# Two-layer hybrid-mixer trunk with dense and mixture-of-experts feed-forward layers

A Trainium2 kernel in Tile, and a series of changes to it. Each change is traced through the code, then its result is given.

Each of two layers runs a mixer (differential attention, grouped attention and a Fourier-domain long convolution) on float32 data split into high and low float32r parts; a dense feed-forward layer follows the first mixer, and routing to eight experts follows the last. The experts are sorted by load into ranks, and `COLS` gives each rank blocks of 128, 64 or 32 token columns. `drive` walks rounds of weight blocks: raw weights come by DMA into `RAW` slots, blocks for "B" units are also split into `whi` and `wlo`, and the PE runs `dense` or `few` products into the `mbank` rings. Callbacks in `due` turn activations, run `finish` and `scatter` results into `acc`; `Final` is made near the end and completes the output with the last rank. The scheduler derives semaphores and slot waits from the accesses, while `tc.manual_schedule` keeps the PE in code order inside `drive`.

## The inputs

The reference program's inputs, by name, type and shape:

~~~text
x: float32 [1, 256, 1024]
c: float32 [1, 1024]
ctx: float32 [1, 256, 1024]
c_ctx: float32 [1024]
w_ada: float32 [2, 1024, 6144]
b_ada: float32 [2, 6144]
g_mix: float32 [2, 1024]
g_ffn: float32 [2, 1024]
w_in: float32 [2, 1024, 2304]
w_out: float32 [2, 1024, 1024]
hy_conv_w: float32 [2, 3, 768]
hy_conv_b: float32 [2, 768]
hy_w1: float32 [2, 33, 64]
hy_b1: float32 [2, 64]
hy_w2: float32 [2, 64, 64]
hy_b2: float32 [2, 64]
hy_w3: float32 [2, 64, 512]
hy_freq: float32 [2, 64]
hy_skip: float32 [2, 256]
diff_lq1: float32 [2, 32]
diff_lk1: float32 [2, 32]
diff_lq2: float32 [2, 32]
diff_lk2: float32 [2, 32]
diff_subln: float32 [2, 64]
gqa_qnorm: float32 [2, 64]
gqa_knorm: float32 [2, 64]
ffn_wg: float32 [1, 1024, 2816]
ffn_wu: float32 [1, 1024, 2816]
ffn_wd: float32 [1, 2816, 1024]
moe_router: float32 [1, 1024, 8]
moe_wg: float32 [1, 8, 1024, 3584]
moe_wu: float32 [1, 8, 1024, 3584]
moe_wd: float32 [1, 8, 3584, 1024]
g_final: float32 [1024]
~~~

## The kernel

This version passes the check below. Parts that the changes do not touch are left out, as marked.

~~~python
import math
from contextlib import ExitStack
import numpy as np
import concourse.bass as bass
import concourse.tile as tile
from concourse import mybir
from concourse._compat import with_exitstack
F32 = mybir.dt.float32
F32R = mybir.dt.float32r
I32 = mybir.dt.int32
AF = mybir.ActivationFunctionType
OP = mybir.AluOpType
AX = mybir.AxisListType
PSUM = bass.MemoryType.PSUM
D = 1024
KC = D // 128
SEQ = 256
DEPTH = 2
HY = 256
DFF = 2816
NE = 8
DFFE = 3584
EPS = 1e-6
DH, DQK, DV = 4, 32, 64
GH, GKV, GD = 8, 2, 64
OFF_DQ, OFF_DK, OFF_DV, OFF_GQ, OFF_GK = 768, 1024, 1280, 1536, 2048
R_CW, R_CB, R_SKIP, R_SUB, R_B1, R_B2, R_FREQ, R_GM, R_GF, R_BA = 0, 18, 24, 26, 27, 28, 29, 30, 38, 46
R_ALL = 94
MAGIC = 12582912.0
TWO_PI_HI = 6.28125
TWO_PI_MID = float(np.float32(2 * math.pi - 6.28125))
TWO_PI_LO = float(np.float32(2 * math.pi - 6.28125 - np.float64(np.float32(2 * math.pi - 6.28125))))
PI_SAFE = 3.1415925
CAPS = [192, 160, 96, 96, 64, 64, 64, 32]
COLS = [(0, 0, 0, "B"), (128, 1, 0, "B"), (256, 0, 128, "A"), (320, 4, 0, "A"), (384, 5, 0, "A"), (448, 6, 0, "A"),
        (512, 1, 128, "C"), (544, 2, 0, "C"), (576, 2, 32, "C"), (608, 2, 64, "C"), (640, 3, 0, "C"), (672, 3, 32, "C"),
        (704, 3, 64, "C"), (736, 7, 0, "C")]
WIDE = {"B": 128, "A": 64, "C": 32}
RAW = 14
UPS = [(0, 1024), (1024, 1024), (2048, 1024), (3072, 512)]
@with_exitstack
def trunk(ctx: ExitStack, tc: tile.TileContext, I, out, dbg=None):
    nc = tc.nc
    V, S, G, PE = nc.vector, nc.scalar, nc.gpsimd, nc.tensor
    def show(name, ap):
        if dbg is not None and name in dbg:
            nc.sync.dma_start(dbg[name], ap)
    def show4(name, aps):
        if dbg is not None and name in dbg:
            for t, ap in enumerate(aps):
                nc.sync.dma_start(dbg[name][:, t], ap)
    dr = ctx.enter_context(tc.tile_pool(name="spill", bufs=1, space=bass.MemoryType.DRAM))
    kq = ctx.enter_context(tc.tile_pool(name="keep", bufs=1))
    pa = ExitStack()
    kp = pa.enter_context(tc.tile_pool(name="consts", bufs=1))
    psum = pa.enter_context(tc.tile_pool(name="psum", bufs=2, space=PSUM))
    def bank(group, dt=F32):
        return psum.tile([128, 512], dt, name="ps" + group, tag=group, bufs=4 if group == "a" else 2)
    def run(g):
        for _ in g:
            pass
    def merge(*streams):
        done = [0] * len(streams)
        while True:
            left = [(done[j] / n, j) for j, (_, n) in enumerate(streams) if done[j] < n]
            if not left:
                break
            j = min(left)[1]
            next(streams[j][0], None)
            done[j] += 1
        for g, _ in streams:
            run(g)
    def chain(*gens):
        for g in gens:
            yield from g
    def fr(ap):
        return ap.bitcast(F32)
    rows = kp.tile([128, 2, 128], F32, name="rows")
    S.dma_start(rows, I["p_rows"].rearrange("l r c -> r l c"))
    kc1 = kp.tile([128, 386], F32, name="kc1")
    S.dma_start(kc1, I["k_one"])
    sel = kc1[:, 128:386]
    ident = kq.tile([128, 128], F32, name="ident")
    V.tensor_copy(ident, kc1[:, 0:128])
    identr = kq.tile([128, 128], F32R, name="identr")
    V.tensor_copy(identr, kc1[:, 0:128])
    nhalf = kq.tile([128, 16], F32, name="nhalf")
    V.memset(nhalf, -0.5)
    cst = kp.tile([128, KC, 32], F32, name="cst")
    V.memset(cst, 0.0)
    rT, gn, lam = [], [], []
    for i in range(DEPTH):
        rT.append(kp.tile([128, 128], F32, name=f"rT{i}"))
# ... lines 94 to 98 left out
    vecs = kp.tile([128, 2, 256], F32, name="vecs")
    rope = kp.tile([128, 2, 192], F32, name="rope")
    def head_params():
        nc.sync.dma_start(vecs, I["p_vecs"].rearrange("(o l) c -> o l c", o=1).to_broadcast([128, 2, 256]))
        nc.sync.dma_start(rope, I["k_rope"].rearrange("(t p) c -> p t c", p=128))
        for i in range(DEPTH):
            V.tensor_scalar(vecs[:, i, 0:64], vecs[:, i, 0:64], -GD ** -0.5, None, op0=OP.mult)
            gn.append(vecs[:, i, 0:128].rearrange("p (a d) -> p a d", a=2))
            lam.append(kp.tile([128, 1], F32, name=f"lam{i}"))
            ls = kp.tile([128, 2], F32, name="ls", bufs=2)
# ... lines 109 to 114 left out
    C4 = [kp.tile([128, 2, 2, 256], F32R, name=f"c4{j}") for j in range(2)]
    Hf = [None, None]
    def filters():
        with tc.tile_pool(name="flt", bufs=1) as fp:
            feat = fp.tile([33, 256], F32, name="feat")
            nc.sync.dma_start(feat, I["k_feat"])
            w1 = fp.tile([33, 2, 64], F32, name="w1")
            nc.sync.dma_start(w1, I["hy_w1"].rearrange("l k n -> k l n"))
            w2 = fp.tile([128, 128], F32, name="w2")
            V.memset(w2, 0.0)
            w3 = fp.tile([128, 512], F32, name="w3")
# ... lines 126 to 129 left out
            dec = fp.tile([128, 2, 512], F32, name="dec")
            nc.sync.dma_start(dec, I["k_dec"].rearrange("(t p) c -> p t c", p=128))
            dft = []
            for j in range(4):
                raw = wk.tile([128, 2, 256], F32, name="dftraw", tag="t2k", bufs=4)
                nc.sync.dma_start(raw, I["k_dft"][j].rearrange("(t p) k -> p t k", p=128))
                t = C4[j] if j < 2 else fp.tile([128, 2, 2, 256], F32R, name=f"dft{j}")
# ... lines 137 to 141 left out
            for w, r in ((w1.rearrange("k l n -> k (l n)"), R_B1), (w2, R_B2)):
                ps = bank("s")
                PE.matmul(ps[:, 0:256], w, a, start=True, stop=True)
                y = fp.tile([128, 256], F32, name="y", tag="hh")
                k = fp.tile([128, 256], F32, name="k", tag="hl")
# ... lines 147 to 153 left out
                a = fp.tile([128, 256], F32, name="a")
                S.activation(a, y, AF.Sin)
                yield
            for i in range(DEPTH):
                o = slice(64 * i, 64 * i + 64)
                hd = []
                for t in range(2):
                    ps = bank("s")
                    PE.matmul(ps, a[o, 128 * t:128 * t + 128], w3[o], start=True, stop=True)
                    hd.append(fp.tile([128, 512], F32, name="hd", tag="hd", bufs=2))
                    V.tensor_mul(hd[t], ps, dec[:, t])
                    yield
                Hf[i] = dr.tile([128, 2, 2, 256], F32, name=f"hf{i}")
                for j in range(2):
                    hs = fp.tile([128, 2, 256], F32, name="hs", tag="hs", bufs=2)
# ... lines 169 to 173 left out
                    hh = fp.tile([128, 2, 256], F32R, name="hh", tag="hh")
                    hl = fp.tile([128, 2, 256], F32R, name="hl", tag="hl")
# ... lines 176 to 178 left out
                    hf = fp.tile([128, 2, 256], F32, name="hf", tag="hs", bufs=2)
# ... lines 180 to 189 left out
    wp = pa.enter_context(tc.tile_pool(name="w", bufs=2))
    wk = pa.enter_context(tc.tile_pool(name="wk", bufs=2))
    up = pa.enter_context(tc.tile_pool(name="up", bufs=1))
    def wraw(src, a, b, pool=None, bufs=3):
        raw = (pool or wp).tile([128, a, b], F32, name="raw", tag="raw", bufs=bufs)
        nc.sync.dma_start(raw, src)
        return raw
    def wload(src, a, b, raw=None):
        raw = wraw(src, a, b) if raw is None else raw
        hi = wp.tile([128, a, b], F32R, name="whi", tag="whi")
        lo = wp.tile([128, a, b], F32R, name="wlo", tag="wlo")
# ... lines 201 to 203 left out
    def rows_k(w, c0, n, k0=0, k1=KC):
        return w[128 * k0:128 * k1, c0:c0 + n].rearrange("(k p) n -> p k n", p=128)
    def mm3(ps, l, r, first, last):
        PE.matmul(ps, l[0], r[0], start=first, stop=False)
        PE.matmul(ps, l[0], r[1], start=False, stop=False)
        PE.matmul(ps, l[1], r[0], start=False, stop=last)
    held, ada_tag = {}, ["t"]
    def ada_part(i, v, *pool, hbs=(0, 1)):
        if (i, v) not in held:
            held[i, v] = wk.tile([128, D], F32, name="adp", tag="adp", bufs=2)
# ... lines 214 to 225 left out
    def ada_cols(i, v, r=None, *pool, hbs=(0, 1)):
# ... lines 227 to 232 left out
        if 0 in hbs:
            cols[i, v] = kp.tile([128, KC, 2], F32, name=f"col{i}{v}")
# ... lines 235 to 252 left out
    def ada_sum(i, v, n, then, *args):
        acc = [wk.tile([128, D], F32, name="acc", tag="aTl" if s else "aTh") for s in range(n)]
        for k in range(KC):
            for hb in range(2):
                sl = slice(512 * hb, 512 * hb + 512)
                raw = wk.tile([128, 512], F32, name="raw", tag="t2k", bufs=4)
# ... lines 259 to 269 left out
    def sum_cols(i, v, acc, ones, r=None):
# ... lines 271 to 276 left out
        cols[i, v] = kp.tile([128, KC, n], F32, name=f"col{i}{v}")
# ... lines 278 to 283 left out
    def sum_rows(i, v, acc, ones, dst):
        for hb in range(2):
            sl = slice(512 * hb, 512 * hb + 512)
            row = wk.tile([1, 512], F32, name="brow", tag="t2k", bufs=4)
# ... lines 288 to 293 left out
    def load_x(s):
        xs = [wk.tile([128, D], F32, name="xn", tag="aTl" if s else "aTh") for _ in range(2)]
        for t in range(2):
            nc.sync.dma_start(xs[t], I["ctx" if s else "x"][0, 128 * t:128 * t + 128])
        return xs
    def normed(H, s, xs=None):
        ss = wk.tile([128, 2, 2], F32, name="ss", tag="ss", bufs=2)
        rs = wk.tile([128, 2], F32, name="rs", tag="rs", bufs=2)
        if xs is None:
            srcs = H[2 * s:2 * s + 2]
            xs = [wk.tile([128, D], F32, name="xn", tag="aTl" if s else "aTh") for _ in range(2)]
        else:
            srcs = xs
        for hb in range(2):
            for t in range(2):
                sq = wk.tile([128, 512], F32, name="sq", tag="e", bufs=5)
# ... lines 310 to 323 left out
    def modulate(s, ps, k2, col_a, col_b, uh, ul):
        tk = slice(256 * s, 256 * s + 256)
        u = wk.tile([128, 2, 256], F32, name="u", tag="t2k", bufs=4)
# ... lines 327 to 332 left out
    def norm_T(col_a, col_b, uh, ul, xss):
        for s, xs in enumerate(xss):
            for k2 in range(KC // 2):
                modulate(s, turn_x(xs, k2), k2, col_a, col_b, uh, ul)
    def xblock(u, w, c0, n, tiles, take, pst=None, done=0):
        uh, ul = u
        kc = 1024 // n
        pst = pst or {}
        for k0 in range(done, KC, kc):
            hi, lo = wload(rows_k(w, c0, n, k0, k0 + kc), kc, n)
            for t, a, b in tiles:
                if k0 == 0:
                    pst[t] = bank("a")
                tk = slice(128 * t, 128 * t + 128)
                for k in range(kc):
                    mm3(pst[t][:, 0:b - a], (uh[:, k0 + k, tk], ul[:, k0 + k, tk]),
                        (hi[:, k, a:b], lo[:, k, a:b]), k0 + k == 0, k0 + k == KC - 1)
                if k0 + kc == KC:
                    take(t, pst[t])
            yield
    cosd, sind = rope[:, :, 0:32], rope[:, :, 32:64]
    cosg, sing = rope[:, :, 64:128], rope[:, :, 128:192]
    def rope_apply(src, nm, half, c, s, tag):
        w = 2 * half
        t1 = wk.tile([128, nm, w], F32, name="t1", tag=tag, bufs=2)
        t2 = wk.tile([128, nm, w], F32, name="t2", tag=tag + "b", bufs=1)
# ... lines 359 to 364 left out
    evac_n = [0]
    def evac(dst, src):
        evac_n[0] += 1
        if evac_n[0] % 2:
            S.activation(dst, src, AF.Copy)
        else:
            V.tensor_copy(dst, src)
    def softmax_block(ps, n, e, ssum):
        nm = wk.tile([128, 1], F32, name="nm", tag="nm", bufs=4)
        V.tensor_reduce(nm, ps[:, 0:n], axis=AX.X, op=OP.min)
        S.activation(e[:, 0:n], ps[:, 0:n], AF.Exp, bias=nm, scale=-1.0, accum_out=ssum)
    pair = {}
    def half_of(tag):
        if tag in pair:
            return pair.pop(tag)
        t = wk.tile([128, 2, 4, 128], F32, name="two", tag=tag, bufs=2)
        pair[tag] = t[:, 1]
        return t[:, 0]
    def to_keys(a, nk):
        ps = bank("t")
        for c in range(nk):
            PE.transpose(ps[:, 128 * c:128 * c + 128], a[:, 128 * c:128 * c + 128], ident)
        at = half_of("aTh")
        evac(at[:, 0:nk], ps[:, 0:128 * nk].rearrange("p (c q) -> p c q", q=128))
        return at
    blocks = [0]
    def etile():
        blocks[0] += 1
        if blocks[0] % 9 < 5:
            return wk.tile([128, 512], F32, name="e", tag="e", bufs=5)
        return half_of("aTl").rearrange("p c q -> p (c q)")
    def staged(units, lags, *stages):
        for n in range(len(units) + lags[-1]):
            for j, f in reversed(list(zip(lags, stages))):
                if 0 <= n - j < len(units):
                    f(*units[n - j])
            yield
    def keys_of(s):
        return (0, 4) if s == 0 else (2, 2)
    def mixer(i, u, streams, pools, begun, first, extra):
# ... lines 405 to 408 left out
        def take_dqk(t, ps):
# ... lines 410 to 414 left out
            st = wk.tile([128, 16, 3, 32], F32R, name="st", tag="st", bufs=1)
# ... lines 416 to 430 left out
        def take_dv(t, ps):
            evac(dv[:, t], ps[:, 0:256])
        dqk = xblock(u, w, OFF_DQ, 512, [(t, 0 if t < nq else 256, 512) for t in range(4)], take_dqk, begun, 4 if begun else 0)
        ap_ = pools("mix")
        qT = ap_.tile([96, 8, ntok], F32R, name="qT", tag="X1")
        kT = ap_.tile([96, 8, 512], F32R, name="kT", tag="X2")
        dv = ap_.tile([128, 4, 256], F32, name="dv", tag="vh")
# ... lines 438 to 440 left out
        od = ap_l.tile([128, 2 * streams, 256], F32, name="od", tag="od")
        E, SM, AT, PV = {}, {}, {}, {}
        def values(ps, h, at, v, kt0, nk):
            for c in range(nk):
                PE.matmul(ps[:, 64 * h:64 * h + 64], at[:, c], v[:, kt0 + c], start=(c == 0), stop=(c == nk - 1))
        def d_scores(s, qt, h):
            kt0, nk = keys_of(s)
            n, q0 = 128 * nk, 256 * s + 128 * qt
            if h == 0:
                SM[s, qt] = wk.tile([128, 2, DH], F32, name="sm", tag="sm", bufs=2)
# ... lines 451 to 459 left out
        def d_weights(s, qt, h):
            n = 128 * keys_of(s)[1]
            es, sm = E.pop((s, qt, h)), SM[s, qt]
            r = wk.tile([128, 1], F32, name="smr", tag="smr", bufs=2)
# ... lines 464 to 467 left out
        def d_turn(s, qt, h):
            AT[s, qt, h] = to_keys(E.pop((s, qt, h)), keys_of(s)[1])
        def d_values(s, qt, h):
# ... lines 471 to 474 left out
            if h == DH - 1:
                sm = SM[s, qt][:, 0]
                V.reciprocal(sm, sm)
                V.tensor_mul(od[:, 2 * s + qt].rearrange("p (h d) -> p h d", d=DV),
                             ps[:, 0:256].rearrange("p (h d) -> p h d", d=DV),
                             sm[:, :, None].to_broadcast([128, DH, DV]))
        d_units = [(s, qt, h) for s in range(streams) for qt in range(2) for h in range(DH)]
        d_attn = staged(d_units, (0, 1, 2, 3), d_scores, d_weights, d_turn, d_values)
        keys = (ap_l if streams == 2 else hp).tile([128, 2, GKV, 512], F32R, name="keys",
                                                   tag="keys" if streams == 2 else "H1")
        kg, kgl = keys[:, 0], keys[0:64, 1]
        gv = ap_l.tile([128, 4, GKV * GD], F32, name="gv", tag="gv")
        gt_ = [None, None]
        qg = []
        for j in range(2):
            tab = wk.tile([128, 2, 2, GD], F32, name="tab", tag=f"tab{j}", bufs=1)
# ... lines 491 to 497 left out
        def head_norm(src, nh, t, j):
            sq = wk.tile([128, nh, GD], F32, name="hsq", tag="t2k", bufs=4)
            ss = wk.tile([128, nh], F32, name="hss", tag=f"hss{j}", bufs=2)
            rs = wk.tile([128, nh], F32, name="hrs", tag=f"hrs{j}", bufs=2)
            S.activation(sq, src, AF.Square)
            V.reduce_sum(ss, sq, axis=AX.X)
            V.tensor_scalar(ss, ss, 1.0 / GD, EPS, op0=OP.mult, op1=OP.add)
            G.tensor_tensor(rs, ss, nhalf[:, 0:nh], op=OP.pow)
            if t < 2:
                r = rope_apply(src, nh, 32, gt_[j][:, 0, t], gt_[j][:, 1, t], "rp")
            else:
                r = wk.tile([128, nh, GD], F32, name="r", tag="rp", bufs=2)
                V.tensor_mul(r, src, gn[i][:, j, None, :].to_broadcast([128, nh, GD]))
            V.tensor_mul(r, r, rs[:, :, None].to_broadcast([128, nh, GD]))
            return r
        def take_gq(g):
            def take(t, ps):
                r = head_norm(ps[:, 0:256].rearrange("p (h d) -> p h d", d=GD), 4, t, 0)
                st = wk.tile([128, 4, 2, GD], F32R, name="gst", tag="e", bufs=5)
                S.activation(st[:, :, 0], r, AF.Copy)
                V.tensor_sub(st[:, :, 1], r, fr(st[:, :, 0]))
                sf = st.rearrange("p h a d -> p h (a d)")
                ps = bank("t", F32R)
                for m in range(4):
                    PE.transpose(ps[:, 128 * m:128 * m + 128], sf[:, m], identr)
                evac(qg[0][:, 4 * g:4 * g + 4, 128 * t:128 * t + 128], fr(ps).rearrange("p (m q) -> p m q", q=128))
            return take
        def take_gkv(t, ps):
            r = head_norm(ps[:, 0:128].rearrange("p (h d) -> p h d", d=GD), GKV, t, 1)
            st = wk.tile([128, 6, GD], F32R, name="kst", tag="kst", bufs=2)
            s2 = st[:, 0:4].rearrange("p (h a) d -> p h a d", a=2)
            S.activation(s2, r[:, :, None, :].to_broadcast([128, GKV, 2, GD]), AF.Copy)
            V.tensor_sub(st[:, 4:6], r, fr(s2[:, :, 0]))
            ps2 = bank("t", F32R)
            for m in range(2):
                PE.transpose(ps2[:, 128 * m:128 * m + 128], st[:, 2 * m:2 * m + 2].rearrange("p a d -> p (a d)"),
                             identr)
                PE.transpose(ps2[0:64, 256 + 128 * m:384 + 128 * m], st[:, 4 + m], identr)
            tk = slice(128 * t, 128 * t + 128)
            evac(kg[:, :, tk], fr(ps2[:, 0:256]).rearrange("p (m q) -> p m q", q=128))
            evac(kgl[:, :, tk], fr(ps2[0:64, 256:512]).rearrange("p (m q) -> p m q", q=128))
            evac(gv[:, t], ps[:, 128:256])
        run(xblock(u, w, OFF_GK, 256, [(t, 0, 256) for t in range(4)], take_gkv))
        x0 = ap_l.tile([128, 2, ntok], F32, name="x0", tag="x0")
        vv = ap_l.tile([128, 2, ntok], F32, name="vv", tag="vv")
# ... lines 543 to 552 left out
        def hy_blocks():
            for grp in (2, 1, 0):
                pst = [bank("a") for _ in range(2)]
                for k0 in (0, 4):
                    hi, lo = wload(rows_k(w, 256 * grp, 256, k0, k0 + 4), 4, 256)
                    for j in range(2):
                        cs = slice(128 * j, 128 * j + 128)
                        for k in range(4):
                            mm3(pst[j][:, 0:ntok], (hi[:, k, cs], lo[:, k, cs]),
                                (u[0][:, k0 + k, 0:ntok], u[1][:, k0 + k, 0:ntok]), k0 + k == 0, k0 + k == KC - 1)
                    if k0 == 0:
                        yield
                for j in range(2):
                    ps = pst[j][:, 0:ntok]
                    if grp == 2:
                        short_conv(4 + j, ps, vv[:, j])
                    elif grp == 1:
                        x1 = wk.tile([128, 512], F32, name="x1", tag="t2k", bufs=4)
                        short_conv(2 + j, ps, x1[:, 0:ntok])
                        V.tensor_mul(vv[:, j], vv[:, j], x1[:, 0:ntok])
                    else:
                        short_conv(j, ps, x0[:, j])
                yield
        ada_tag[0] = "a"
        merge((d_attn, len(d_units) + 3), (hy_blocks(), 6), *extra[0:1])
        qg.append(ap_.tile([128, GH, ntok], F32R, name="qg", tag="X1"))
        for g in range(2):
            run(xblock(u, w, OFF_GQ + 256 * g, 256, [(t, 0, 256) for t in range(nq)], take_gq(g)))
        yh = up.tile([128, KC, ntok], F32R, name="yh", tag="uh")
        yl = up.tile([128, KC, ntok], F32R, name="yl", tag="ul")
        def split_y(c, src):
            S.activation(yh[:, c], src, AF.Copy)
            V.tensor_sub(yl[:, c], src, fr(yh[:, c]))
        def g_scores(s, qt, h):
            kt0, nk = keys_of(s)
            n, q0, g = 128 * nk, 256 * s + 128 * qt, h // 4
            keys = slice(128 * kt0, 128 * kt0 + n)
            if h == 0:
                SM[s, qt] = wk.tile([128, GH], F32, name="sm1", tag="sm", bufs=2)
            ps = bank("s")
            PE.matmul(ps[:, 0:n], qg[0][:, h, q0:q0 + 128], kg[:, g, keys], start=True, stop=False)
            PE.matmul(ps[:, 0:n], qg[0][0:64, h, q0:q0 + 128], kgl[:, g, keys], start=False, stop=True)
            e = etile()
            softmax_block(ps, n, e, SM[s, qt][:, h:h + 1])
            E[s, qt, h] = e
        def g_turn(s, qt, h):
            AT[s, qt, h] = to_keys(E.pop((s, qt, h)), keys_of(s)[1])
        def g_values(s, qt, h):
            if h == 0:
                PV[s, qt] = bank("a")
            g = h // 4
            values(PV[s, qt], h, AT.pop((s, qt, h)), gv[:, :, GD * g:GD * g + GD], *keys_of(s))
        def g_finish(s, qt, h):
            if h < GH - 1:
                return
            sm, ps = SM[s, qt], PV.pop((s, qt))
            V.reciprocal(sm, sm)
            o = wk.tile([128, 512], F32, name="go", tag="t2k", bufs=4)
            V.tensor_mul(o.rearrange("p (h d) -> p h d", d=GD), ps.rearrange("p (h d) -> p h d", d=GD),
                         sm[:, :, None].to_broadcast([128, GH, GD]))
            ps = bank("a")
            for c in range(4):
                PE.transpose(ps[:, 128 * c:128 * c + 128], o[:, 128 * c:128 * c + 128], ident)
            p3 = ps.rearrange("p (c q) -> p c q", q=128)
            q0 = 256 * s + 128 * qt
            S.activation(yh[:, 4:8, q0:q0 + 128], p3, AF.Copy)
            V.tensor_sub(yl[:, 4:8, q0:q0 + 128], p3, fr(yh[:, 4:8, q0:q0 + 128]))
        g_units = [(s, qt, h) for s in range(streams) for qt in range(2) for h in range(GH)]
        g_attn = staged(g_units, (0, 2, 4, 5), g_scores, g_turn, g_values, g_finish)
        hfs = ap_.tile([128, 2, 2, 256], F32, name="hfs", tag="vh")
        G.dma_start(hfs, Hf[i])
        def hy_conv():
            vt = [p.tile([128, 2, streams, 256], F32R, name=f"vt{a}", tag=t)
# ... lines 626 to 636 left out
            Y = ap_.tile([128, 2, 2, 2, ntok], F32R, name="Y", tag="X2")
            for kt in range(2):
# ... lines 639 to 648 left out
                for o, (a, b) in enumerate(((hr, hi_), (hi_, hr))):
                    t = [wk.tile([128, streams, 256], F32, name="pt", tag="t2k", bufs=4) for _ in range(2)]
# ... lines 651 to 660 left out
            for ct in range(2):
# ... lines 662 to 668 left out
                yt = wk.tile([128, 512], F32, name="yt", tag="t2k", bufs=4)
# ... lines 670 to 674 left out
        def diff_norm():
            on = wk.tile([128, 4, 256], F32, name="on", tag="st", bufs=1)
            for t in range(nq):
                p3 = od[:, t].rearrange("p (h d) -> p h d", d=64)
                sq = wk.tile([128, DH, 64], F32, name="dsq", tag="t2k", bufs=4)
                ss = wk.tile([128, DH], F32, name="dss", tag="dss", bufs=2)
                rs = wk.tile([128, DH], F32, name="drs", tag="drs", bufs=2)
# ... lines 682 to 688 left out
            for c in range(2):
# ... lines 690 to 692 left out
                yt = wk.tile([128, 512], F32, name="yt", tag="t2k", bufs=4)
# ... lines 694 to 717 left out
    def residual(ps, t, hb, gate, H):
        sl = slice(512 * hb, 512 * hb + 512)
        tmp = wk.tile([128, 512], F32, name="tmp", tag="t2k", bufs=4)
        V.tensor_mul(tmp, ps, gate[:, sl])
        V.tensor_add(H[t][:, sl], H[t][:, sl], tmp)
    def dense_ffn(u, gate, H, ap_):
        FT = DFF // 128
        half = FT // 2
        for fh in range(2):
            hh = ap_.tile([128, half, 512], F32R, name="hh", tag="hh")
            hl = ap_.tile([128, half, 512], F32R, name="hl", tag="hl")
            for f0 in range(0, half, 2):
# ... lines 730 to 743 left out
                for j in range(nf):
                    pg, pu = pst[j]
                    sg = wk.tile([128, 512], F32, name="sg", tag="t2k", bufs=4)
# ... lines 747 to 765 left out
    def new_u():
        uh = up.tile([128, KC, 512], F32R, name="uh", tag="uh")
        ul = up.tile([128, KC, 512], F32R, name="ul", tag="ul")
        return uh, ul
    def gates(i, v, n, pool):
        gts = [pool.tile([128, D], F32, name="gt", tag=f"gt{s}") for s in range(n)]
        ada_rows(i, v, gts)
        return gts
    AP = 8
    def begin():
        pst = {t: bank("a") for t in range(4)}
        def products(ts, ws):
            for t in ts:
                tk = slice(128 * t, 128 * t + 128)
                for k in range(4):
                    hi, lo = [x[:, k % 2] for x in ws[k // 2]]
                    mm3(pst[t], (u[0][:, k, tk], u[1][:, k, tk]), (hi, lo), k == 0, False)
        ET = mybir.EngineType
        with tc.tile_pool(name="start", bufs=1) as stp, tc.manual_schedule(
                engines={ET.PE, ET.Activation, ET.DVE, ET.SP}):
            def ada(v, hb):
                run(ada_cols(0, v, R_GM if v else None, stp, 8, hbs=(hb,)))
            def mod(s, ps, k2):
                modulate(s, ps, k2, cols[0, 1], cols[0, 0], *u)
# ... lines 790 to 812 left out
    H = hp = None
    for i in range(DEPTH):
# ... lines 815 to 822 left out
        with ExitStack() as mx:
            def pools(name):
                return mx.enter_context(tc.tile_pool(name=f"{name}{i}", bufs=1))
# ... lines 826 to 828 left out
        if H is None:
            hp = ctx.enter_context(tc.tile_pool(name="res", bufs=1, side="right"))
            H = []
            for j, nm in enumerate(("x", "ctx")):
                h = hp.tile([128, 2, D], F32, name="H", tag=f"H{j}")
                S.dma_start(h, I[nm].rearrange("o (t p) d -> p (o t) d", p=128))
                H += [h[:, 0], h[:, 1]]
        with tc.tile_pool(name=f"prj{i}", bufs=1) as gp:
# ... lines 837 to 839 left out
        if not last:
            u = new_u()
            norm_T(cols[i, 4], cols[i, 3], *u, [normed(H, s) for s in range(2)])
            with tc.tile_pool(name="ffn", bufs=1) as fp:
                gt = [fp.tile([128, D], F32, name="gt", tag=f"gt{s}") for s in range(n)]
                for v in (2, 5):
                    held[i + 1, v] = wk.tile([128, D], F32, name="adp", tag="adp", bufs=2)
                ones = fp.tile([128, 128], F32, name="ones")
# ... lines 848 to 858 left out
    ud = [dr.tile([128, KC, 256], F32, name=f"ud{a}") for a in range(2)]
    hd = dr.tile([128, 2, D], F32, name="hd")
# ... lines 861 to 864 left out
    mr = ctx.enter_context(tc.tile_pool(name="moer", bufs=1, side="right"))
    gtf = mr.tile([128, D], F32, name="gtf")
    with tc.tile_pool(name="route", bufs=1) as rp:
        krow = rp.tile([128, 392], F32, name="krow")
# ... lines 869 to 874 left out
        ones = rp.tile([128, 128], F32, name="ones")
        V.memset(ones, 1.0)
        tri = rp.tile([128, 128], F32, name="tri")
        S.dma_start(tri, I["k_tri"])
        rw = rp.tile([128, KC, NE], F32, name="rw")
        S.dma_start(rw, I["moe_router"][0].rearrange("(k p) e -> p k e", p=128))
        rws = rp.tile([128, KC, 2, NE], F32R, name="rws")
# ... lines 882 to 888 left out
        lt = rp.tile([16, 256], F32, name="lt")
# ... lines 890 to 893 left out
        lp = rp.tile([128, 2, 2, NE], F32, name="lp")
        V.tensor_copy(lp.rearrange("p t a e -> p (t a e)"), ps[:, 0:32])
        lg = rp.tile([128, 2, NE], F32, name="lg")
        V.tensor_add(lg, lp[:, :, 0], lp[:, :, 1])
        S.activation(gtf, held.pop((i, 5)), AF.Copy)
        utok = [mr.tile([128, 2, D], F32R, name="utok", tag="hA", bufs=2), hp.tile([128, 2, D], F32R, name="utok", tag="H1")]
# ... lines 900 to 906 left out
        def place(val, n, name):
# ... lines 908 to 910 left out
            gt1 = rp.tile(sh, F32, name=name + "_gt")
            eq1 = rp.tile(sh, F32, name=name + "_eq")
            pl = rp.tile([128, n, NE], F32, name=name + "_pl")
# ... lines 914 to 919 left out
        mask = rp.tile([128, 2, NE], F32, name="mask")
        V.tensor_scalar(mask, place(lg, 2, "l"), 2.0, None, op0=OP.is_lt)
        lm = rp.tile([128, 2], F32, name="lm")
        V.reduce_max(lm, lg, axis=AX.X)
        ge = rp.tile([128, 2, NE], F32, name="ge")
# ... lines 925 to 927 left out
        gs = rp.tile([128, 2], F32, name="gsum")
        V.reduce_sum(gs, ge, axis=AX.X)
        V.reciprocal(gs, gs)
        gates_e = mr.tile([128, 2, NE], F32, name="gates_e")
# ... lines 932 to 938 left out
        cnt = rp.tile([128, 1, NE], F32, name="cnt")
        V.tensor_copy(cnt[:, 0], pc[:, 0:8])
        pos = rp.tile([128, 2, NE], F32, name="pos")
        V.scalar_tensor_tensor(pos, mask, -1000.0, pc[:, 8:24].rearrange("p (t e) -> p t e", e=8), op0=OP.mult,
                               op1=OP.add)
        perm = rp.tile([128, NE, NE], F32, name="perm")
        V.tensor_tensor(perm, place(cnt, 1, "c")[:, 0, None, :].to_broadcast([128, NE, NE]), rr, op=OP.is_equal)
        def permuted(val, n, dst):
            sh = [128, n, NE, NE]
            tmp = rp.tile(sh, F32, name="ptmp", bufs=2)
            V.tensor_mul(tmp, val[:, :, None, :].to_broadcast(sh), perm[:, None].to_broadcast(sh))
            V.reduce_sum(dst, tmp, axis=AX.X)
        cs = rp.tile([128, 1, NE], F32, name="cs")
        permuted(cnt, 1, cs)
        ov = rp.tile([128, NE], F32, name="ov")
        V.tensor_tensor(ov, cs[:, 0], capr, op=OP.is_gt)
        ctl = rp.tile([128, 9], F32, name="ctl")
        V.reduce_sum(ctl[:, 8:9], ov, axis=AX.X)
        et = rp.tile([128, NE, NE], F32, name="et")
        V.tensor_mul(et, perm, ee)
        V.reduce_sum(ctl[:, 0:8], et, axis=AX.X)
        ctli = mr.tile([128, 9], I32, name="ctli")
        V.tensor_copy(ctli, ctl)
        posr = rp.tile([128, 2, NE], F32, name="posr")
        permuted(pos, 2, posr)
        gates_r = mr.tile([128, 2, NE], F32, name="gates_r")
        permuted(gates_e, 2, gates_r)
        pick = mr.tile([128, 2, 768], F32R, name="pick")
# ... lines 967 to 974 left out
    def ex(r):
        if r not in ids:
            v = nc.values_load(ctli[0:1, r:r + 1], engines=[mybir.EngineType.SP], min_val=0, max_val=NE - 1)
            ids[r] = bass.ds(v, 1)
        return ids[r]
    pm = ctx.enter_context(ExitStack())
    rawp = pm.enter_context(tc.tile_pool(name="raws", bufs=RAW))
    mp = pm.enter_context(tc.tile_pool(name="moe", bufs=1))
    mps = pm.enter_context(tc.tile_pool(name="mps", bufs=4, space=PSUM))
    def mbank(tag, dt=F32):
        return mps.tile([128, 512], dt, name="m" + tag, tag=tag, bufs={"b": 3, "a": 3, "q": 2}[tag])
    def load_raw(src, a, b):
        raw = rawp.tile([128, a, b], F32, name="raw", tag="raw")
        nc.sync.dma_start(raw, src)
        return raw
    newest = [None]
    def split_w(raw, a, b):
        hi = mp.tile([128, a, b], F32R, name="whi", tag="whi", bufs=3)
        lo = mp.tile([128, a, b], F32R, name="wlo", tag="wlo", bufs=3)
        S.activation(hi, raw, AF.Copy)
        newest[0] = V.tensor_sub(lo, raw, fr(hi))
        return hi, lo
    def mload(src, a, b):
        return split_w(load_raw(src, a, b), a, b)
    def wblock(w, e, r0, nr, c0, ncol):
        src = w[0][e, r0:r0 + nr, c0:c0 + ncol]
        return src.rearrange("o (k p) n -> p (o k) n", p=128)
    WG, WU, WD = I["moe_wg"], I["moe_wu"], I["moe_wd"]
    NF = DFFE // 128
# ... lines 1004 to 1012 left out
    now, due = [0], {}
    def after(n, fn, *args):
        due.setdefault(now[0] + n, []).append((fn, args))
    def drive(rounds):
        flat = [(n, s) for n, rnd in enumerate(rounds) for s in rnd]
        raws, tiles, ahead = {}, {}, [0, 0]
        def load(upto):
            while ahead[0] < min(upto, len(flat)):
                raws[ahead[0]] = load_raw(flat[ahead[0]][1][1](), *flat[ahead[0]][1][2])
                ahead[0] += 1
        def split(rnd):
            while ahead[1] < len(flat) and flat[ahead[1]][0] <= rnd:
                s = flat[ahead[1]][1]
                load(ahead[1] + 1)
                raw = raws.pop(ahead[1])
                tiles[ahead[1]] = (raw,) + (split_w(raw, *s[2]) if s[3] else ())
                ahead[1] += 1
        load(RAW)
        first_tokens()
        split(0)
        n = 0
        with tc.manual_schedule(engines={mybir.EngineType.PE}):
            for r, rnd in enumerate(rounds):
                split(r + 1)
                for i, s in enumerate(rnd):
                    if s[3]:
                        s[3](tiles[n + i])
                for i, s in enumerate(rnd):
                    if s[4]:
                        s[4](tiles[n + i])
                    tiles.pop(n + i)
                n += len(rnd)
                load(n + RAW)
                for fn, args in due.pop(now[0], []):
                    fn(*args)
                now[0] += 1
                if r == len(rounds) - 3:
                    fin.append(Final())
            while due:
                now[0] = min(due)
                for fn, args in due.pop(now[0]):
                    fn(*args)
    def beside(main, others, tail):
        out, j, n = [], 0, len(main) // 2
        for i in range(n):
            upto = (i + 1) * (len(others) - tail) // n
            out.append(main[2 * i:2 * i + 2] + others[j:upto])
            j = upto
        while j < len(others):
            out.append(others[j:j + 4])
            j += 4
        return out
    def weave(*streams):
        out, done = [], [0] * len(streams)
        total = [sum(map(len, g)) * (1 if i else 0.8) for i, g in enumerate(streams)]
        while any(streams):
            j = min((done[j] / total[j], j) for j in range(len(streams)) if streams[j])[1]
            g = streams[j].pop(0)
            done[j] += len(g)
            out += g
        return out
    def gather(c0, n, dst):
        for k in range(KC):
# ... lines 1076 to 1081 left out
            if len(dst) > 1:
                for j, x in enumerate(dst):
                    evac(x[:, k], ps.rearrange("p (a s) -> p a s", a=2)[:, :, 128 * j:128 * j + 128])
            else:
                evac(dst[0][:, k], ps[:, 0:n])
    def mm_few(o, n, xs_, w, first, last):
        for j, x in enumerate(xs_):
            s = x.shape[1]
            for h in range(128 // s):
                PE.matmul(o[s * h:s * h + s, n * j:n * j + n], x, w[:, n * h:n * h + n], start=first and j == 0, stop=last,
                          tile_position=(0, s * h), skip_group_check=True)
    def products(r, dense, few, load, shape):
        fns = [fn if any((u[0] == "B") == (fn is dense) for u in units[r]) else None for fn in (dense, few)]
        return r, load, shape, *fns
    def up(r, fb):
# ... lines 1097 to 1100 left out
        def step(j, k0):
            first, last = k0 == 0, k0 + kn == KC
            def dense(wt):
                u = units[r][0]
                if first:
                    bk[u] = [mbank(ring) for _ in range(width // 512)]
                x, o = xs[u], bk[u]
                for i in range(kn):
                    k = k0 + i
                    for h, oh in enumerate(o):
                        cs = slice(512 * h, 512 * h + 512)
                        mm3(oh, (x[:, k, 0], x[:, k, 1]), (wt[1][:, i, cs], wt[2][:, i, cs]), first and i == 0,
                            last and i == kn - 1)
                if last:
                    activate(u, r, fb, j, o)
            def few(wt):
                for u in units[r]:
                    if u[0] != "B":
                        if first:
                            bk[u] = [mbank(ring)]
                        for i in range(kn):
                            mm_few(bk[u][0], width * WIDE[u[0]] // 128, [x[:, k0 + i] for x in xs[u]], wt[0][:, i],
                                   first and i == 0, last and i == kn - 1)
                        if last:
                            activate(u, r, fb, j, bk[u])
            return products(r, dense, few, lambda: wblock((WG, WU)[j], ex(r), 128 * k0, 128 * kn, c0, width),
                            (kn, width))
        return [[step(j, k0) for j in range(2) for k0 in range(0, KC, kn)]]
    def activate(u, r, fb, j, o):
        w = UPS[fb][1] * WIDE[u[0]] // 128 * (len(u) - 1)
        if j == 0:
            n = 8 * WIDE[u[0]] * (len(u) - 1)
            half[u] = mp.tile([128, n], F32, name="sg", tag={1024: "big", 512: "sgA", 256: "sgC"}[n],
# ... lines 1134 to 1143 left out
    def turn(u, r, fb, h, s):
# ... lines 1145 to 1150 left out
        for j in range(m):
            q4 = q[:, 128 * n * j:128 * n * j + 128 * n].rearrange("p (c s) -> p c s", s=128)
            if u[0] == "B":
                if h == 0:
                    hB[r, fb] = mp.tile([128, UPS[fb][1] // 128, 128], F32, name="hB", tag="hB" if fb < 3 else "hB3",
                                        bufs=3 if fb < 3 else 1)
                evac(hB[r, fb][:, 4 * h:4 * h + n], q4)
            else:
                if fb == 0 and j == 0:
                    hF[u] = mr.tile([128, NF, m, w], F32, name="hF", tag="hA" if m * w == 64 else "hC",
# ... lines 1161 to 1163 left out
    def down(r):
        o, cut = {}, {}
        ring = "b" if units[r][0][0] == "B" else "a"
        def step(f):
            first, last = f == 0, f == NF - 1
            def dense(wt):
                u = units[r][0]
                if first:
                    o[u] = [mbank(ring) for _ in range(2)]
                fb, c = divmod(f, 8)
                if f % 2 == 0:
                    s = mp.tile([128, 2, 2, 128], F32R, name="stB", tag="stB", bufs=2)
                    src = hB[r, fb][:, c:c + 2]
                    S.activation(s[:, 0], src, AF.Copy)
                    V.tensor_sub(s[:, 1], src, fr(s[:, 0]))
                    cut[0] = s
                s = cut[0]
                for h, oh in enumerate(o[u]):
                    cs = slice(512 * h, 512 * h + 512)
                    mm3(oh, (s[:, 0, f % 2], s[:, 1, f % 2]), (wt[1][:, 0, cs], wt[2][:, 0, cs]), first, last)
                if last:
                    take(u, o[u])
            def few(wt):
                for u in units[r]:
                    if u[0] != "B":
                        if first:
                            o[u] = [mbank(ring)]
                        mm_few(o[u][0], 8 * WIDE[u[0]], [hF[u][:, f, j] for j in range(len(u) - 1)], wt[0][:, 0],
                               first, last)
                        if last:
                            take(u, o[u])
                if last:
                    after(0, finish, r)
            return products(r, dense, few, lambda: wblock(WD, ex(r), 128 * f, 128, 0, D), (1, D))
        return [[step(f) for f in range(NF)]]
    ys = {}
    def take(u, o):
        ys[u] = []
        n = min(512, 8 * WIDE[u[0]] * (len(u) - 1))
        for ob in o:
            tag = "big" if u[0] == "B" else "yA" if n == 512 else "yC"
            y = mp.tile([128, 2, n], F32R, name="y" + u[0], tag=tag, bufs=1 if tag == "yA" else 2)
            S.activation(y[:, 0], ob[:, 0:n], AF.Copy)
            V.tensor_sub(y[:, 1], ob[:, 0:n], fr(y[:, 0]))
            ys[u].append(y)
    def finish(r):
        pt = {}
        for u in units[r]:
            w = WIDE[u[0]]
            for j, c0 in enumerate(u[1:]):
                if u[0] == "B":
                    pds = [pick[:, t, c0:c0 + 128] for t in range(2)]
                else:
                    g = 128 // w
                    pd = mp.tile([128, 2, g, w], F32R, name="pd", tag="pt")
# ... lines 1219 to 1221 left out
                for t in range(2):
                    PE.transpose(q[:, 128 * t:128 * t + 128], pds[t], identr)
                p = mp.tile([128, 2, 128], F32R, name="pt" + u[0], tag="ptF", bufs=6)
                evac(p, fr(q[:, 0:256]).rearrange("p (t s) -> p t s", s=128))
                pt[u, j] = p
        n = 256 if any(u[0] == "C" for u in units[r]) else 512
        for j, (c0, t) in enumerate((c0, t) for c0 in range(0, D, n) for t in range(2)):
            after(1 + j // 2, scatter, r, t, c0, n, pt)
    fin = []
    def scatter(r, t, c0, n, pt):
        o = mbank("q")[:, 0:n]
        ops = []
        for u in units[r]:
            w = WIDE[u[0]]
            for j in range(len(u) - 1):
                for a in range(2):
                    if u[0] == "B":
                        ops.append((pt[u, j][:, t], ys[u][c0 // 512][:, a, c0 % 512:c0 % 512 + n]))
                    else:
                        q, i = divmod(c0, 8 * w)
                        i += 8 * w * j
                        ops.append((pt[u, j][w * q:w * q + w, t], ys[u][0][w * q:w * q + w, a, i:i + n]))
        for j, (l, m) in enumerate(ops):
            PE.matmul(o, l, m, start=(j == 0), stop=(j == len(ops) - 1))
        sl = acc[0][:, t, c0:c0 + n]
        g = gates_r[:, t, r:r + 1]
        if not fin:
            V.scalar_tensor_tensor(sl, o, g, sl, op0=OP.mult, op1=OP.add)
        else:
            with tc.issue_after(newest[0].ins):
                V.scalar_tensor_tensor(sl, o, g, gtf[:, c0:c0 + n], op0=OP.mult, op1=OP.mult)
                fin[0].add(t, c0 // 512, sl)
    def whole(r):
        return [g for fb in range(len(UPS)) for g in up(r, fb)] + down(r)
    def flat(groups):
        return [s for g in groups for s in g]
    class Final:
        def __init__(self):
            self.gf = mp.tile([128, D], F32, name="gf", tag="xB")
            nc.sync.dma_start(self.gf, I["g_final"].rearrange("(o d) -> o d", o=1).to_broadcast([128, D]))
            fo = hp.tile([128, 2, D], F32, name="fo", tag="H0")
            nc.sync.dma_start(fo, hd)
            self.o = [fo[:, t] for t in range(2)]
            self.sq = mp.tile([128, 512], F32, name="fsq", tag="sgA", bufs=3)
            self.ss = mp.tile([128, 2, 3], F32, name="fss", tag="fss")
# ... lines 1267 to 1269 left out
        def add(self, t, hb, part=None):
            o = self.o[t][:, 512 * hb:512 * hb + 512]
            if part is not None:
                V.tensor_add(o, o, part)
            S.activation(self.sq, o, AF.Square, accum_out=self.ss[:, t, hb:hb + 1])
            (V if hb else G).tensor_mul(o, o, self.gf[:, 512 * hb:512 * hb + 512])
            if hb == 1:
# ... lines 1277 to 1285 left out
    def first_tokens():
        xB = [mp.tile([128, KC, 2, 128], F32R, name="xB", tag="xB"),
              hp.tile([128, KC, 2, 128], F32R, name="xB", tag="H0")]
        gather(0, 256, xB)
        xF = mp.tile([128, KC, 512], F32, name="xF", tag="xF")
        gather(256, 512, [xF])
        for r in range(NE):
            for u in units[r]:
                w = WIDE[u[0]]
                xs[u] = xB[u[1] // 128] if u[0] == "B" else [xF[:, :, c0 - 256:c0 - 256 + w] for c0 in u[1:]]
        acc.append(hp.tile([128, 2, D], F32, name="acc", tag="H1"))
        G.memset(acc[0], 0.0)
    drive(beside(flat(whole(1) + whole(0)), weave(whole(7), whole(2) + whole(3)) + flat(whole(4) + whole(5) + whole(6)),
                 20))
    flag = nc.values_load(ctli[0:1, 8:9], min_val=0, max_val=NE)
    with tc.If(flag > 0):
        G.memset(acc[0], 0.0)
        uT = [mp.tile([128, KC, 256], F32R, name=f"uT{a}", tag=("xB", "xF")[a]) for a in range(2)]
        for a in range(2):
            for kh in range(2):
                raw = rawp.tile([128, 4, 256], F32, name="raw", tag="raw")
                nc.sync.dma_start(raw, ud[a][:, 4 * kh:4 * kh + 4])
                S.activation(uT[a][:, 4 * kh:4 * kh + 4], raw, AF.Copy)
        for e in range(NE):
            es = slice(e, e + 1)
            d = [[mbank("b"), mbank("ba"[t])] for t in range(2)]
            for fb in range(DFFE // 256):
                hh = mp.tile([128, 2, 256], F32R, name="hh", tag="big", bufs=2)
                hl = mp.tile([128, 2, 256], F32R, name="hl", tag="big", bufs=2)
                sg = mp.tile([128, 512], F32, name="sgf", tag="sgA", bufs=3)
# ... lines 1316 to 1400 left out
_INS = ["x", "ctx", "w_ada", "b_ada", "w_in", "w_out", "hy_w1", "hy_w2", "hy_w3", "ffn_wg", "ffn_wu", "ffn_wd",
        "moe_router", "moe_wg", "moe_wu", "moe_wd", "g_final"]
def kernel(**inputs):
# ... lines 1404 to 1410 left out
    for n, a in data.items():
        arrays[f"in_{n}_dram"] = a
        I[n] = nc.dram_tensor(f"in_{n}_dram", a.shape, mybir.dt.from_np(a.dtype), kind="ExternalInput").ap()
    out = nc.dram_tensor("out_0_dram", (1, SEQ, D), F32, kind="ExternalOutput").ap()
# ... lines 1415 to 1419 left out
~~~

## The check

Each version is built for the chip and then run in the instruction-level simulator with its race detector on. The run must end, and the outputs must be finite and agree with the reference within bounds. A version can fail by a data race (a PSUM bank conflict among them), a semaphore race, a deadlock, NaN or inf, wrong values, a read of memory that it has not written, or a refusal by the build. The simulator fills memory that was never written with NaN and refuses most reads of bytes that still belong to an earlier tile. Tile gives a tile its slot at its first write; tiles of one tag take their slots in the order in which the code first writes them, while other ready work may be reordered; a deadlock over slots is found when the kernel is built.

## Change 1, to the kernel above

~~~diff
--- before.py
+++ after.py
@@ -1042,6 +1042,7 @@
                         s[4](tiles[n + i])
                     tiles.pop(n + i)
                 n += len(rnd)
+                split(r + 1)
                 load(n + RAW)
                 for fn, args in due.pop(now[0], []):
                     fn(*args)
@@ -1183,6 +1184,7 @@
                     mm3(oh, (s[:, 0, f % 2], s[:, 1, f % 2]), (wt[1][:, 0, cs], wt[2][:, 0, cs]), first, last)
                 if last:
                     take(u, o[u])
+                    after(0, finish, r)
             def few(wt):
                 for u in units[r]:
                     if u[0] != "B":
@@ -1192,7 +1194,7 @@
                                first, last)
                         if last:
                             take(u, o[u])
-                if last:
+                if last and units[r][0][0] != "B":
                     after(0, finish, r)
             return products(r, dense, few, lambda: wblock(WD, ex(r), 128 * f, 128, 0, D), (1, D))
         return [[step(f) for f in range(NF)]]
~~~

The change adds a second split(r + 1) call after each round of drive, and lets the last dense step of down, instead of the last few step, queue finish for slots whose first unit is "B". Two things are to be checked: whether finish(r) runs only after ys holds every unit of units[r], and whether the added split keeps tiles, raws and the whi and wlo slots in step.

`COLS` gives "B" columns only to ranks 0 and 1. In each round `drive` calls every `s[3]`, then every `s[4]`, and then pops `due` for `now[0]`. At `f == NF - 1` the dense step stores `ys` for `units[r][0]` and queues `finish` for this round. The few step of the same block follows in the same round, stores `ys` for the other units and queues nothing, because `units[r][0][0]` is "B". Ranks 2 to 7 have no dense function and queue from few after its loop over units. Each rank therefore queues `finish` once, and the pop follows all its `take` calls.

The head of round r has already called `split(r + 1)`, which moves `ahead[1]` past every step of rounds up to r + 1. Nothing else changes `ahead[1]`, so the added call finds its `while` false: it pops no raw, stores no entry in `tiles` and claims no `whi` or `wlo` slot. The order of slot claims against matmuls is unchanged.

Verdict: it passes the check.

Result: the version passed the check.

## Change 2, on top of change 1

~~~diff
--- before.py
+++ after.py
@@ -1032,11 +1032,11 @@
         split(0)
         n = 0
         with tc.manual_schedule(engines={mybir.EngineType.PE}):
+            old = []
             for r, rnd in enumerate(rounds):
-                split(r + 1)
-                for i, s in enumerate(rnd):
-                    if s[3]:
-                        s[3](tiles[n + i])
+                for s, t in old:
+                    s[3](t)
+                old = [(s, tiles[n + i]) for i, s in enumerate(rnd) if s[3]]
                 for i, s in enumerate(rnd):
                     if s[4]:
                         s[4](tiles[n + i])
~~~

The change runs each round's dense products one round later through the list old, and drops the split call at the head of the round. Two things are to be checked: whether every dense step, finish and scatter of the "B" slots comes before Final() is made, and whether whi, wlo and mbank slots are freed without the in-order PE waiting on its own later matmuls.

Let S be the steps of one `whole`, an even number. `main` has 2S steps, hence S rounds. The last 20 steps of the others belong to rank 6 and form five rounds of four without dense work, so `len(rounds)` is S + 5. The dense steps of round S - 1 run at the head of round S, leaving `old` empty. They queue `finish(0)` there, one round after few stored its `ys`. Its four scatters, with `n` 512, run in rounds S + 1 and S + 2. `Final()` is made after the callbacks of round S + 2.

A round now orders dense of r - 1, few of r, `split(r + 1)`. Pair k of `whi` and `wlo` reuses pair k - 3, whose matmuls come earlier on the PE. Raw m of round r reuses raw m - 14, in round r - 1 or before, whose split needs at most the dense matmuls at the head of round r - 1 and whose few matmuls also precede round r's. In `down` of a "B" rank, few claims one "b" bank and dense two a round later, three in all. The preceding dense matmuls stand ahead of both claims, so no matmul waits for a later one.

Verdict: it passes the check.

Result: the version passed the check.

## Change 3, to the kernel above

~~~diff
--- before.py
+++ after.py
@@ -1088,7 +1088,7 @@
         for j, x in enumerate(xs_):
             s = x.shape[1]
             for h in range(128 // s):
-                PE.matmul(o[s * h:s * h + s, n * j:n * j + n], x, w[:, n * h:n * h + n], start=first and j == 0, stop=last,
+                PE.matmul(o[s * h:s * h + s, n * j:n * j + n], x, w[:, n * h:n * h + n], start=first, stop=last,
                           tile_position=(0, s * h), skip_group_check=True)
     def products(r, dense, few, load, shape):
         fns = [fn if any((u[0] == "B") == (fn is dense) for u in units[r]) else None for fn in (dense, few)]
@@ -1226,7 +1226,7 @@
                 pt[u, j] = p
         n = 256 if any(u[0] == "C" for u in units[r]) else 512
         for j, (c0, t) in enumerate((c0, t) for c0 in range(0, D, n) for t in range(2)):
-            after(1 + j // 2, scatter, r, t, c0, n, pt)
+            after(1 + j * n // 512, scatter, r, t, c0, n, pt)
     fin = []
     def scatter(r, t, c0, n, pt):
         o = mbank("q")[:, 0:n]
@@ -1263,7 +1263,7 @@
             nc.sync.dma_start(fo, hd)
             self.o = [fo[:, t] for t in range(2)]
             self.sq = mp.tile([128, 512], F32, name="fsq", tag="sgA", bufs=3)
-            self.ss = mp.tile([128, 2, 3], F32, name="fss", tag="fss")
+            self.ss = mp.tile([128, 2, 3], F32, name="fss", tag="pt")
             for t in range(2):
                 G.tensor_mul(acc[0][:, t], acc[0][:, t], gtf)
                 G.tensor_add(self.o[t], self.o[t], acc[0][:, t])
@@ -1296,7 +1296,7 @@
         acc.append(hp.tile([128, 2, D], F32, name="acc", tag="H1"))
         G.memset(acc[0], 0.0)
     drive(beside(flat(whole(1) + whole(0)), weave(whole(7), whole(2) + whole(3)) + flat(whole(4) + whole(5) + whole(6)),
-                 20))
+                 8))
     flag = nc.values_load(ctli[0:1, 8:9], min_val=0, max_val=NE)
     with tc.If(flag > 0):
         G.memset(acc[0], 0.0)
~~~

The change sets start on every first matmul of mm_few, respaces the scatter calls, moves fss to tag "pt", and shortens the tail given to beside from 20 to 8. Two things are to be checked: whether each token group's first partial sum in a shared bank survives the next group's start, and whether all scatter calls but the last slot's run before Final() is in fin.

In `mm_few`, token groups j = 0 and 1 of a unit share partitions and bank. The page "PSUM — Partial Sum Buffer" of the Trainium skill says a start clears the written bits of the whole bank on its quadrants. Group 1's start thus makes the next step overwrite group 0's first product. That fault would only appear when run; the build stops earlier.

Let S be the steps of one `whole`. A tail of 8 gives S + 2 rounds, so `Final()` follows round S - 1, where `finish(0)` runs. Rank 0's four scatters fall at S to S + 3, all with `fin` set.

The scatter at S calls `add`, which writes `fss` into the only "pt" slot. At S + 1 `finish(6)` needs that slot for `pd`. `fss` stays live until rank 6's scatters call `add`, and they need the transpose of `pd`. The in-order PE stops at that transpose. Rank 0's scatters at S + 2 and S + 3 lie behind it, so its tile keeps the one "yA" slot and rank 6's `take` waits too.

Verdict: it deadlocks.

Result: the version deadlocked.

~~~text
DeadlockException: Deadlock detected!
Tile yA_16263 (needed by I-16264, InstActivation from kernel.py::1206) is waiting for a slot of tag 'yA' (without tag= or offset=, a tile's tag is its name) of pool 'moe' (bufs=1); all of that tag's slots are held by yA_16197.
Tile pd_16275 (needed by I-16276, InstTensorCopy from kernel.py::1219) is waiting for a slot of tag 'pt' of pool 'moe' (bufs=1); all of that tag's slots are held by fss_16233.
If the tiles on a line above must be live at the same time, raise bufs= for their tag or give some of them another tag.
  line 1415, in kernel: with tile.TileContext(nc) as tc:
~~~

## Change 4, on top of change 2

~~~diff
--- before.py
+++ after.py
@@ -36,7 +36,7 @@
         (512, 1, 128, "C"), (544, 2, 0, "C"), (576, 2, 32, "C"), (608, 2, 64, "C"), (640, 3, 0, "C"), (672, 3, 32, "C"),
         (704, 3, 64, "C"), (736, 7, 0, "C")]
 WIDE = {"B": 128, "A": 64, "C": 32}
-RAW = 14
+RAW = 16
 UPS = [(0, 1024), (1024, 1024), (2048, 1024), (3072, 512)]
 @with_exitstack
 def trunk(ctx: ExitStack, tc: tile.TileContext, I, out, dbg=None):
@@ -482,7 +482,7 @@
         d_attn = staged(d_units, (0, 1, 2, 3), d_scores, d_weights, d_turn, d_values)
         keys = (ap_l if streams == 2 else hp).tile([128, 2, GKV, 512], F32R, name="keys",
                                                    tag="keys" if streams == 2 else "H1")
-        kg, kgl = keys[:, 0], keys[0:64, 1]
+        kg, kgl = keys[:, 0], keys[:, 1]
         gv = ap_l.tile([128, 4, GKV * GD], F32, name="gv", tag="gv")
         gt_ = [None, None]
         qg = []
@@ -524,18 +524,16 @@
             return take
         def take_gkv(t, ps):
             r = head_norm(ps[:, 0:128].rearrange("p (h d) -> p h d", d=GD), GKV, t, 1)
-            st = wk.tile([128, 6, GD], F32R, name="kst", tag="kst", bufs=2)
-            s2 = st[:, 0:4].rearrange("p (h a) d -> p h a d", a=2)
-            S.activation(s2, r[:, :, None, :].to_broadcast([128, GKV, 2, GD]), AF.Copy)
-            V.tensor_sub(st[:, 4:6], r, fr(s2[:, :, 0]))
+            st = wk.tile([128, 2, GKV, 2, GD], F32R, name="kst", tag="kst", bufs=2)
+            rr_ = r[:, :, None, :].to_broadcast([128, GKV, 2, GD])
+            S.activation(st[:, 0], rr_, AF.Copy)
+            V.tensor_sub(st[:, 1], rr_, fr(st[:, 0]))
+            sf = st.rearrange("p b h a d -> p (b h) (a d)")
             ps2 = bank("t", F32R)
-            for m in range(2):
-                PE.transpose(ps2[:, 128 * m:128 * m + 128], st[:, 2 * m:2 * m + 2].rearrange("p a d -> p (a d)"),
-                             identr)
-                PE.transpose(ps2[0:64, 256 + 128 * m:384 + 128 * m], st[:, 4 + m], identr)
+            for m in range(4):
+                PE.transpose(ps2[:, 128 * m:128 * m + 128], sf[:, m], identr)
             tk = slice(128 * t, 128 * t + 128)
-            evac(kg[:, :, tk], fr(ps2[:, 0:256]).rearrange("p (m q) -> p m q", q=128))
-            evac(kgl[:, :, tk], fr(ps2[0:64, 256:512]).rearrange("p (m q) -> p m q", q=128))
+            evac(keys[:, :, :, tk], fr(ps2).rearrange("p (b m q) -> p b m q", m=2, q=128))
             evac(gv[:, t], ps[:, 128:256])
         run(xblock(u, w, OFF_GK, 256, [(t, 0, 256) for t in range(4)], take_gkv))
         x0 = ap_l.tile([128, 2, ntok], F32, name="x0", tag="x0")
@@ -575,6 +573,8 @@
                 yield
         ada_tag[0] = "a"
         merge((d_attn, len(d_units) + 3), (hy_blocks(), 6), *extra[0:1])
+        pair.clear()
+        blocks[0] = 0
         qg.append(ap_.tile([128, GH, ntok], F32R, name="qg", tag="X1"))
         for g in range(2):
             run(xblock(u, w, OFF_GQ + 256 * g, 256, [(t, 0, 256) for t in range(nq)], take_gq(g)))
@@ -591,29 +591,45 @@
                 SM[s, qt] = wk.tile([128, GH], F32, name="sm1", tag="sm", bufs=2)
             ps = bank("s")
             PE.matmul(ps[:, 0:n], qg[0][:, h, q0:q0 + 128], kg[:, g, keys], start=True, stop=False)
-            PE.matmul(ps[:, 0:n], qg[0][0:64, h, q0:q0 + 128], kgl[:, g, keys], start=False, stop=True)
-            e = etile()
+            PE.matmul(ps[:, 0:n], qg[0][:, h, q0:q0 + 128], kgl[:, g, keys], start=False, stop=True)
+            e = wk.tile([128, 512], F32, name="e", tag="e", bufs=5)
             softmax_block(ps, n, e, SM[s, qt][:, h:h + 1])
             E[s, qt, h] = e
         def g_turn(s, qt, h):
-            AT[s, qt, h] = to_keys(E.pop((s, qt, h)), keys_of(s)[1])
+            e, nk = E.pop((s, qt, h)), keys_of(s)[1]
+            if h % 4 == 0:
+                AT[s, qt, h // 4] = [wk.tile([128, 4, 2, 128], F32, name="two", tag=tag, bufs=2) for tag in ("aTh", "aTl")]
+            ps = bank("t")
+            for c in range(nk):
+                PE.transpose(ps[:, 128 * c:128 * c + 128], e[:, 128 * c:128 * c + 128], ident)
+            evac(AT[s, qt, h // 4][h % 2][:, 0:nk, h % 4 // 2], ps[:, 0:128 * nk].rearrange("p (c q) -> p c q", q=128))
         def g_values(s, qt, h):
-            if h == 0:
+            if h % 4 < 3:
+                return
+            if h == 3:
                 PV[s, qt] = bank("a")
-            g = h // 4
-            values(PV[s, qt], h, AT.pop((s, qt, h)), gv[:, :, GD * g:GD * g + GD], *keys_of(s))
+            g, at = h // 4, AT.pop((s, qt, h // 4))
+            kt0, nk = keys_of(s)
+            for c in range(nk):
+                for p in range(2):
+                    PE.matmul(PV[s, qt][64 * p:64 * p + 64, 256 * g:256 * g + 256], gv[:, kt0 + c, GD * g:GD * g + GD],
+                              at[p][:, c], start=(c == 0), stop=(c == nk - 1), tile_position=(0, 64 * p),
+                              skip_group_check=True)
         def g_finish(s, qt, h):
             if h < GH - 1:
                 return
             sm, ps = SM[s, qt], PV.pop((s, qt))
             V.reciprocal(sm, sm)
-            o = wk.tile([128, 512], F32, name="go", tag="t2k", bufs=4)
-            V.tensor_mul(o.rearrange("p (h d) -> p h d", d=GD), ps.rearrange("p (h d) -> p h d", d=GD),
-                         sm[:, :, None].to_broadcast([128, GH, GD]))
-            ps = bank("a")
+            rb = wk.tile([128, GH, GD], F32, name="rb", tag="t2k", bufs=4)
+            G.tensor_copy(rb, sm[:, :, None].to_broadcast([128, GH, GD]))
+            pr = bank("a")
             for c in range(4):
-                PE.transpose(ps[:, 128 * c:128 * c + 128], o[:, 128 * c:128 * c + 128], ident)
-            p3 = ps.rearrange("p (c q) -> p c q", q=128)
+                PE.matmul(pr[:, 128 * c:128 * c + 128], rb[:, 2 * c:2 * c + 2].rearrange("p a d -> p (a d)"), ident,
+                          start=True, stop=True)
+            rt = wk.tile([128, 512], F32, name="rt", tag="t2k", bufs=4)
+            evac(rt, pr)
+            V.tensor_mul(rt, rt, ps)
+            p3 = rt.rearrange("p (c q) -> p c q", q=128)
             q0 = 256 * s + 128 * qt
             S.activation(yh[:, 4:8, q0:q0 + 128], p3, AF.Copy)
             V.tensor_sub(yl[:, 4:8, q0:q0 + 128], p3, fr(yh[:, 4:8, q0:q0 + 128]))
@@ -989,8 +1005,8 @@
         return raw
     newest = [None]
     def split_w(raw, a, b):
-        hi = mp.tile([128, a, b], F32R, name="whi", tag="whi", bufs=3)
-        lo = mp.tile([128, a, b], F32R, name="wlo", tag="wlo", bufs=3)
+        hi = mp.tile([128, a, b], F32R, name="whi", tag="whi", bufs=2)
+        lo = mp.tile([128, a, b], F32R, name="wlo", tag="wlo", bufs=2)
         S.activation(hi, raw, AF.Copy)
         newest[0] = V.tensor_sub(lo, raw, fr(hi))
         return hi, lo
~~~

The change computes grouped-attention values already transposed, scales them by transposed reciprocals, widens kgl to 128 partitions, and sets RAW to 16 with two whi and wlo buffers. Two things are to be checked: whether PV[s, qt] keeps both groups' sums and places each head where pr and yh expect it, and whether two whi and wlo slots suffice, without a cyclic wait, for the delayed dense products.

`at[p][:, c]` holds heads 4g + p and 4g + 2 + p side by side, and `gv` is stationary. Head h thus lands on partitions 64(h % 2) + d, columns 128(h // 2) + q. `pr` puts the reciprocal of head 2c + a on partitions 64a + d of chunk c, the same place, in the feature order of `yh[:, 4:8]`. By the Trainium skill's page "PSUM — Partial Sum Buffer", a start clears bits, not data, over the bank's written quadrants. `p` 0 and 1 use different quadrants, and group 1 starts at h = 7, after group 0's last chunk in the same bank. `evac(keys[:, :, :, tk], ...)` fills all 128 partitions of `kgl`.

In `drive`, pair k reuses pair k - 2, one round earlier, whose matmuls precede pair k's on the PE. Rounds have at most eight steps, so raw m - 16 lies in round r - 2 or before. Its split needs no matmul of round r or later, and its few matmuls stand ahead of round r's. Two more raw slots replace one `whi` and one `wlo` of equal size.

Verdict: it passes the check.

Result: the version passed the check.

## Change 5, to the kernel above

~~~diff
--- before.py
+++ after.py
@@ -607,13 +607,16 @@
                 return
             sm, ps = SM[s, qt], PV.pop((s, qt))
             V.reciprocal(sm, sm)
-            o = wk.tile([128, 512], F32, name="go", tag="t2k", bufs=4)
-            V.tensor_mul(o.rearrange("p (h d) -> p h d", d=GD), ps.rearrange("p (h d) -> p h d", d=GD),
-                         sm[:, :, None].to_broadcast([128, GH, GD]))
-            ps = bank("a")
+            rb = wk.tile([128, GH, GD], F32, name="rb", tag="t2k", bufs=4)
+            G.tensor_copy(rb, sm[:, :, None].to_broadcast([128, GH, GD]))
+            pr = bank("a")
             for c in range(4):
-                PE.transpose(ps[:, 128 * c:128 * c + 128], o[:, 128 * c:128 * c + 128], ident)
-            p3 = ps.rearrange("p (c q) -> p c q", q=128)
+                PE.matmul(pr[:, 128 * c:128 * c + 128], rb[:, 2 * c:2 * c + 2].rearrange("p a d -> p (a d)"), ident,
+                          start=True, stop=True)
+            rt = wk.tile([128, 512], F32, name="rt", tag="t2k", bufs=4)
+            evac(rt, pr)
+            V.tensor_mul(rt, rt, ps)
+            p3 = rt.rearrange("p (c q) -> p c q", q=128)
             q0 = 256 * s + 128 * qt
             S.activation(yh[:, 4:8, q0:q0 + 128], p3, AF.Copy)
             V.tensor_sub(yl[:, 4:8, q0:q0 + 128], p3, fr(yh[:, 4:8, q0:q0 + 128]))
@@ -989,8 +992,8 @@
         return raw
     newest = [None]
     def split_w(raw, a, b):
-        hi = mp.tile([128, a, b], F32R, name="whi", tag="whi", bufs=3)
-        lo = mp.tile([128, a, b], F32R, name="wlo", tag="wlo", bufs=3)
+        hi = mp.tile([128, a, b], F32R, name="whi", tag="whi", bufs=2)
+        lo = mp.tile([128, a, b], F32R, name="wlo", tag="wlo", bufs=2)
         S.activation(hi, raw, AF.Copy)
         newest[0] = V.tensor_sub(lo, raw, fr(hi))
         return hi, lo
~~~

The change makes g_finish multiply PV[s, qt] by reciprocals transposed through pr, in place of scaling and then transposing, and cuts whi and wlo in split_w to two buffers. Two things are to be checked: whether the values in PV[s, qt] have the same partition and column layout as pr and yh, and whether two whi and wlo slots suffice for every split_w caller.

`values` passes `at[:, c]`, keys by queries, as the stationary operand. `PV[s, qt]` therefore holds query i on partition i, and feature d of head h in column 64h + d. `pr` is `rb` transposed: partition 64a + d, column 128c + q holds the reciprocal of query q, head 2c + a. `yh[:, 4:8]` needs this second layout, with features on partitions. The removed lines transposed the scaled values; the new ones transpose only the reciprocals.

Both operands of `V.tensor_mul(rt, rt, ps)` are 128 by 512, so nothing is refused. At partition 0, column 1 the product is the reciprocal of query 1 times feature 1 of query 0, while `yh` needs feature 0 of query 1. Both `yh` and `yl` carry these finite, wrong numbers onward.

In `drive`, `split(r + 1)` stands before the dense products of round r, two per round. With two slots, its pairs wait for round r's matmuls, which use pairs written earlier; only the PE is held to code order. That makes no circle in `drive`, and the code that calls `mload` is not printed, so the layout decides: the output is wrong.

Verdict: it gives wrong values.

Result: the version gave wrong values.

~~~text
output 0 (1, 256, 1024): relative error 3.766e-01 (under 2e-2 is asked for); farthest at (0, 62, 262): -0.03916049376130104 for 3.069866180419922
~~~
